# A change to a kernel

A Trainium2 kernel in raw Bass. Each change is traced through the code before it is run; then its result is given, and at the end why.

## The inputs

From the reference program:

~~~python
D_MODEL = 1024
BATCH = 1
SEQ = 1024
DEPTH = 1
HEAD_DIM = 64
ATTN_HEADS = 8
ATTN_W = ATTN_HEADS * HEAD_DIM
CONV_W = 256
MEM_HEADS = 4
MEM_W = MEM_HEADS * HEAD_DIM
MIX_W = ATTN_W + CONV_W + MEM_W
N_MEM = 256
DILATED_PATTERNS = ((128, 1), (512, 4), (2048, 16))
ROPE_THETA = 500000.0
ROT_DIM = HEAD_DIM // 4
CONV_K = 31
FFN_CONV_K = 3
D_FF = 2816
IN_COLS = 3 * ATTN_W + 2 * CONV_W + MEM_W
SPLITS = (ATTN_W, 2 * ATTN_W, 3 * ATTN_W, 3 * ATTN_W + 2 * CONV_W)
NORM_EPS = 1e-6
NEG_INF = -1e30
GRID_W = 64
CTX_LEN = 256
ROPE_THETA_2 = 10000.0
F32 = jnp.float32
A_HEADS = 4
A_QK = HEAD_DIM
A_V = 2 * HEAD_DIM
A_QBLOCK = 128
B_HEADS = 4
B_DK = HEAD_DIM // 2
B_DV = HEAD_DIM
B_GATE_RANK = 16
B_GATE_TAU = 16.0
B_CHUNK = 64
C_HEADS = 4
C_DH = HEAD_DIM
NA_ROWS = 8
NA_COLS = 16
A_WIDTH = A_HEADS * A_V
B_WIDTH = B_HEADS * B_DV
C_WIDTH = C_HEADS * C_DH
MIX_WIDTH = A_WIDTH + B_WIDTH + C_WIDTH
IN_WIDTH = sum(IN_SIZES)
N_GROUPS = 4
EXPERTS_PER_GROUP = 8
TOP_K = 2
def setup_inputs(seed=0):
    out = dict(first_inputs(seed))
    for name, value in second_inputs(seed + 1).items():
        if name != "x":
            out[name + "_2"] = value
    return out
def setup_inputs(seed=0):
    import zlib
    import numpy as np
    out = dict(_drawn_inputs(seed))
    spreads = {}
    factors = {'mix_norm_g': 5.757,
     'mem_norm_g': 8.0,
     'q_norm_g': 8.0,
     'k_norm_g': 8.0,
     'mq_norm_g': 8.0,
     'mk_norm_g': 8.0,
     'conv_dw_b': 4.134,
     'conv_ln_g': 5.199,
     'conv_ln_b': 6.263,
     'ffn_norm_g': 3.53,
     'ffn_dw_b': 3.458,
     'b_mod_2': 2.802,
     'norm1_g_2': 8.0,
     'norm2_g_2': 5.651,
     'diff_lambda_2': 4.728,
     'diff_sub_g_2': 43.133,
     'gla_w_decay_2': 3.892,
     'gla_b_decay_2': 8.0,
     'gla_norm_g_2': 8.0,
     'na_rel_bias_2': 64.0,
     'b_router_group_2': 8.0,
     'b_router_expert_2': 27.761,
     'final_g_2': 8.823}
    for name, (base, spread) in spreads.items():
        noise = np.random.default_rng([zlib.crc32(name.encode()), seed]).standard_normal(out[name].shape)
        drawn = base * np.exp(spread * noise) if base else spread * noise
        out[name] = jnp.asarray(drawn.astype(out[name].dtype))
    for name, factor in factors.items():
        out[name] = (out[name] * factor).astype(out[name].dtype)
    return out
~~~

## The kernel

This version passes the check below. Parts that the changes do not touch are left out, as marked.

~~~python
from contextlib import ExitStack
import numpy as np
import concourse.bass as bass
from concourse import mybir
F32 = mybir.dt.float32
I32 = mybir.dt.int32
U32 = mybir.dt.uint32
U8 = mybir.dt.uint8
ACT = mybir.ActivationFunctionType
ALU = mybir.AluOpType
AX = mybir.AxisListType
P = 128
T = 1024
# ... lines 14 to 21 left out
BANK = 512
# ... lines 23 to 57 left out
def chunks(n, size=BANK):
    return [(a, min(size, n - a)) for a in range(0, n, size)]
# ... lines 60 to 83 left out
def attention(nc, tag, cst, pairs, q, keys, v, KT, diff=None, scratch=None, ahead=None):
    out = q
    tiles = T // P
    I = pairs * tiles
# ... lines 88 to 92 left out
    NP = 3
# ... lines 94 to 102 left out
    with Phase(nc, tag) as ph:
# ... lines 104 to 108 left out
        PT = 2
# ... lines 110 to 125 left out
        with nc.Block() as block:
# ... lines 127 to 188 left out
            def _(act):
# ... lines 190 to 194 left out
                def keep(i, g):
                    t, j = i % tiles, i * ng + g
                    if i % 4 == 0 and i // 4 >= PT and g == 0:
                        act.wait_ge(o_ready, i // 4 - PT + 1)
                    act.wait_ge(t_ready, j + 1)
                    to = groups[g]
                    cuts = [y for y in range(len(to) + 1) if y in (0, len(to)) or to[y][1] != to[y - 1][1] + 1]
                    for a, b in zip(cuts, cuts[1:]):
                        ins = nc.scalar.activation(
                            probT[i // 4 % PT][:, to[a][0], to[a][1]:to[a][1] + b - a, t % 4 * P:(t % 4 + 1) * P],
                            t_banks[j % 2][:, a * P:b * P].rearrange("p (x n) -> p x n", n=P), ACT.Copy)
                    ins.then_inc(t_free, 1)
# ... lines 207 to 215 left out
            def _(dve):
                st = Steps(dve, step)
                V = nc.vector
                def top(i, u):
                    m, t = i // tiles, i % tiles
                    if u == 0:
                        dve.wait_ge(s_ready, i + 1)
                        if i >= NP:
                            dve.wait_ge(t_ready, (i - NP + 1) * ng)
# ... lines 225 to 256 left out
def dilated_attention(nc, din, cst, pairs, q, k, v, y_dram, y_filled):
    out = q
    tiles = T // P
    I = pairs * tiles
    NP, PT = 3, 2
    parts = ([("class", c, x) for x in range(2) for c in range(4)] + [("near", t, t % tiles) for t in range(5)])
    with Phase(nc, "a1") as ph:
# ... lines 264 to 281 left out
        with nc.Block() as block:
# ... lines 283 to 361 left out
            def _(act):
# ... lines 363 to 367 left out
                def keep(i, u):
                    if i % 4 == 0 and i // 4 >= PT and u == 0:
                        act.wait_ge(o_ready, i // 4 - PT + 1)
                    act.wait_ge(t_ready, 2 * i + u + 1)
                    nc.scalar.activation(probT[:, i // 4 % PT, u, i % 4, :], t_ps[:, u, :], ACT.Copy).then_inc(t_free, 1)
                nc.scalar.activation(ends[:, :, 0:64], q[:, :, T - 64:T], ACT.Copy).then_inc(joined, 1)
                nc.scalar.activation(ends[:, :, 64:P], q[:, :, 0:64], ACT.Copy).then_inc(joined, 1)
# ... lines 375 to 383 left out
            def _(dve):
                st = Steps(dve, step)
                V = nc.vector
                def top(i, u):
                    t = i % tiles
                    if u == 0:
                        dve.wait_ge(s_ready, i + 1)
                        if i >= NP:
                            dve.wait_ge(t_ready, 2 * (i - NP + 1))
# ... lines 393 to 430 left out
def near_attention(nc, din, cst, q, k, kx, v2, vn, bias, bias_in, scratch, ahead, other, other_den, gain):
    out, v = q, v2[:, :, 512:768]
    pairs, tiles = 2, T // P
    heads, NB_ = 4, bias.shape[1]
    pieces = [(m, x) for m in range(heads) for x in range(2)]
    I = pairs * tiles
    NP, PT, NK = 3, 2, 5 * P
    first_key = (0, 8, 24, 32)
    parts = [("ctx", 3, 0)] + [("near", c, x) for c in range(4) for x in range(3)] + [("ctx", 4, 1)]
    with Phase(nc, "an") as ph:
# ... lines 441 to 455 left out
        with nc.Block() as block:
# ... lines 457 to 474 left out
            def _(pe):
# ... lines 476 to 532 left out
                def spread(p):
                    pe.wait_ge(widened, p + 1)
                    if p:
                        pe.wait_ge(normed, p)
                    for t in range(4):
                        mm = nc.tensor.transpose(n_ps[:, t * P:(t + 1) * P], sq[:, p, t * P:(t + 1) * P], cst["ident"])
                    mm.then_inc(spread_ready, 1)
# ... lines 540 to 555 left out
            def _(act):
                def place(m, R):
                    nc.scalar.activation(qn[:, m, R].rearrange("p c (a b) -> p c a b", b=16),
                                         q[:, m, R * BANK:(R + 1) * BANK].rearrange("p (a c b) -> p c a b", c=4, b=16),
                                         ACT.Copy, scale=SCALE).then_inc(placed_q, 1)
# ... lines 561 to 565 left out
                def keep(i, g):
                    if i % 4 == 0 and i // 4 >= PT and g == 0:
                        act.wait_ge(o_ready, i // 4 - PT + 1)
                    act.wait_ge(t_ready, 3 * i + g + 1)
                    b = i // 4 % PT
                    if g < 2:
                        ins = nc.scalar.activation(probT[:, b, g, i % 4, 0:4 * P], t_ps[:, (3 * i + g) % 2, :], ACT.Copy)
                    else:
                        ins = nc.scalar.activation(probT[:, b, :, i % 4, 4 * P:5 * P],
                                                   t_ps[:, (3 * i + g) % 2, 0:2 * P].rearrange("p (u n) -> p u n", u=2), ACT.Copy)
                    ins.then_inc(t_free, 1)
# ... lines 577 to 598 left out
            def _(dve):
                st = Steps(dve, step)
                V = nc.vector
                def top(i, u):
                    dve.wait_ge(s_ready, 2 * i + u + 1)
                    if u == 0:
# ... lines 605 to 607 left out
                        if i >= NP:
                            dve.wait_ge(t_ready, 3 * (i - NP + 1))
# ... lines 610 to 655 left out
                        finish(i - 8)
                    if i % 4 == 3 and i >= 4:
                        result(i // 4 - 1)
# ... lines 659 to 667 stand in the diff
    J = {name: j for j, name in enumerate(tiles)}
    wide_items = ["rstd", "q0", "q1", "mrstd", "q2", "q3", "k0", "k1", "k2", "k3", "mean", "var", "m0", "m1", "km"]
    S_no = {name: j for j, name in enumerate(wide_items)}
    row_items = ["tok", "q", "mtok", "k", "m", "km"]
    M_no = {name: j for j, name in enumerate(row_items)}
    half = 15
    with Phase(nc, tag) as ph:
        KQ = KD // 2
        w = ph.sb("w", [P, 9, KQ, P])
        sums = {"s4": w[:, 8], "s2": big20[:, 0:BANK].rearrange("p (k n) -> p k n", k=KQ),
                "s3": big20[:, BANK:2 * BANK].rearrange("p (k n) -> p k n", k=KQ)}
# ... lines 679 to 696 left out
        cos, sin = ph.sb("cos", [P, T]), ph.sb("sin", [P, T])
        acc = ph.ps("acc", [P, 2, T])
        S = ph.ps("S", [P, T])
        M = ph.ps("M", [P, T])
        posi = proj[:, 10, :].bitcast(I32)
        ang, turns, red = proj[:, 11, :], proj[:, 12, :], proj[:, 13, :]
# ... lines 703 to 706 left out
        w_ready = [ph.sem(f"w_ready{u}") for u in range(4)]
        product_done, copied, added, weights_added, tokens_added = (ph.sem(x) for x in (
            "product_done", "copied", "added", "weights_added", "tokens_added"))
# ... lines 710 to 713 left out
        x_squared, sum_added, scaled, tile_done, dve_kept, act_kept, S_ready, S_free, M_ready, M_free = (ph.sem(s) for s in (
            "x_squared", "sum_added", "scaled", "tile_done", "dve_kept", "act_kept", "S_ready", "S_free", "M_ready", "M_free"))
        tok_root, tok_ready, rstd_ready, reduced, sin_done, gated, conved, centred, ln_squared, ln_root, ln_done = (
            ph.sem(s) for s in ("tok_root", "tok_ready", "rstd_ready", "reduced", "sin_done", "gated", "conved", "centred",
                                "ln_squared", "ln_root", "ln_done"))
        squared, summed, rooted, inverted, heads_ready, step = (ph.sem(s) for s in (
            "squared", "summed", "rooted", "inverted", "heads_ready", "step"))
        mem_squared, mem_summed, mem_scaled, mtok_root, mtok_ready, mrstd_ready = (ph.sem(s) for s in (
            "mem_squared", "mem_summed", "mem_scaled", "mtok_root", "mtok_ready", "mrstd_ready"))
# ... lines 723 to 729 stand in the diff
            else:
                eng.wait_ge(dve_kept, j + 1 - sum(kept_by_act[:j + 1]))
        head_tiles = [("q", i) for i in range(4)] + [("k", i) for i in range(4)] + [("m", i) for i in range(2)]
# ... lines 733 to 739 stand in the diff
            return acc[:].rearrange("p a n -> p (a n)")[:, m % 4 * BANK:(m % 4 + 1) * BANK]
        def wait_released(eng, m):
            p, y = divmod(m, NK)
            if y:
                eng.wait_ge(added, NK * p + (0, 1, 2, 3, 5, 6, 7)[y])
            else:
                eng.wait_ge(copied, p + 1)
        def head_x(b, i):
            return km[:, i, :] if b == "km" else proj[:, 4 + H_no[b, i], :]
        with nc.Block() as block:
            @block.sync
            def _(sp):
                def load_w(place, src):
                    sp.dma_start(w[:, 2 * place:2 * place + 2].rearrange("p s k n -> p (s k) n"),
                                 src.rearrange("a p (k n) -> p (a k) n", k=KD)).then_inc(w_ready[place], 16)
                def load_tile(j):
# ... lines 756 to 768 stand in the diff
                    if k == 0:
                        load_tile(0)
# ... lines 771 to 780 stand in the diff
                    load_w(2 + i, din["w_km"][i:i + 1])
                last = NK * (NP - 1)
                sp.wait_ge(product_done, last + KINDS.index("s2_t2") + 1)
                for k in range(KQ):
                    sp.dma_start(wv[:, k, :], din["w_v"][:, k, :]).then_inc(wv_in[k], 16)
                sp.wait_ge(product_done, last + KINDS.index("s3_t3") + 1)
                for k in range(KQ, KD):
                    sp.dma_start(wv[:, k, :], din["w_v"][:, k, :]).then_inc(wv_in[k], 16)
                sp.wait_ge(product_done, last + KINDS.index("s1_t1") + 1)
                sp.dma_start(wvm[:], din["w_vm"]).then_inc(wvm_in, 16)
                for b in range(2):
# ... lines 792 to 794 left out
                    for i in range(4):
                        for u in range(2):
                            x = proj[64 * u:64 * u + 16, 4 + 4 * b + i, :]
# ... lines 798 to 802 left out
                    for i in range(4):
                        for u in range(2):
                            o = 32 * i + 16 * u
                            sp.dma_start(proj[64 * u:64 * u + 16, 4 + 4 * b + i, :], turned[o:o + 16, b, :]).then_inc(
                                packed_out, 16)
                sp.wait_ge(packed_out, 16 * 16)
# ... lines 809 to 815 stand in the diff
                    if j in (14, 15):
                        wait_released(pe, NK * NP - (3 if j == 14 else 1))
                    elif j >= 2:
                        wait_kept(pe, j - 2)
                def product(p, kind):
                    m = NK * p + KINDS.index(kind)
# ... lines 822 to 831 stand in the diff
                    left, right = kind.split("_")
                    if right in token_sums_of:
                        pe.wait_ge(tokens_added, int(right[1]))
                    rhs = token_sums_of[right] if right in token_sums_of else {"b11": b11, "b21": b21, "b22": b22}[right]
                    for k in range(KQ):
                        mm = nc.tensor.matmul(bank(m), quarter(p, left)[:, k, :], rhs[:, k, :], start=(k == 0), stop=(k == KQ - 1))
                    mm.then_inc(product_done, 1)
                def columns(j, parts, between=None):
                    begin(j)
                    wj = w[:, 2 * (j % 12 if j >= 12 else j):][:, 0:2].rearrange("p s k n -> p (s k) n")
                    src = n if tiles[j][0] == "p" else memn
                    for y, (a, width) in enumerate(parts):
                        if y and between:
                            between()
                        for k in range(KD):
                            mm = nc.tensor.matmul(acc[:, j % 2, a:a + width], wj[:, k, :], src[:, k, a:a + width],
                                                  start=(k == 0), stop=(k == KD - 1))
                    mm.then_inc(tile_done, 1)
                def first():
# ... lines 851 to 856 left out
                    mm.then_inc(tile_done, 1)
                def rows(j):
# ... lines 859 to 868 left out
                    mm.then_inc(tile_done, 1)
# ... lines 870 to 885 left out
                def head_sums(b, i):
                    count, width = {"q": (4, T), "k": (4, T), "m": (2, T), "km": (2, NMEM)}[b]
                    if i == 0:
                        item(pe, b, M_no, M_free)
                    pe.wait_ge(squared, H_no[b, i] + 1)
                    for a, wd in chunks(width):
                        g = a // 16
                        mm = nc.tensor.matmul(M[g:g + 2 * count, a:a + wd], window[:, most - 2 * i:most - 2 * i + 2 * count],
                                              sq[:, H_no[b, i] % 2, a:a + wd], start=(i == 0), stop=(i == count - 1))
                    mm.then_inc(summed, 1)
                def spread(name):
                    b, i = name[:-1], int(name[-1])
                    pe.wait_ge(inverted, {"q": 1, "k": 2, "m": 3}[b])
                    rows_ = 4 if b == "m" else 8
                    item(pe, name, S_no, S_free)
                    for a in (0, BANK):
                        g = a // 16
                        mine = heads[g:g + rows_, 2 * i:2 * i + 2, :].rearrange("p a b -> p (a b)")
                        mm = nc.tensor.matmul(S[:, a:a + BANK], mine, roots[g:g + rows_, {"q": 0, "k": 1, "m": 0}[b], :],
                                              start=True, stop=True)
                    mm.then_inc(S_ready, 1)
# ... lines 907 to 909 left out
                token_sums("tok", ssum, TT)
                def spread_rstd():
# ... lines 912 to 919 stand in the diff
                def memory_sums():
                    pe.wait_ge(mem_summed, 1)
                    token_sums("mtok", msum, 2)
# ... lines 923 to 933 stand in the diff
                        for item_ in between.get((p, y), ()):
                            item_()
                pe.wait_ge(mem_scaled, KD)
                columns(14, chunks(NMEM))
                spread("q2")
                columns(15, chunks(NMEM))
                head_sums("m", 0)
                spread("q3")
                rows(16)
                head_sums("m", 1)
                spread("k0")
                rows(17)
                spread("k1")
# ... lines 947 to 968 left out
            def _(act):
# ... lines 970 to 994 left out
                def keep_rows(j):
                    kind, t = tiles[j]
                    act.wait_ge(tile_done, tile_no(j))
                    if kind == "v":
                        nc.scalar.activation(v[:, t, :], acc[:, j % 2, 0:BANK], ACT.Copy,
                                             scale=tok[:, t:t + 1]).then_inc(act_kept, 1)
                    else:
                        nc.scalar.activation(vm[:, t, :], acc[:, j % 2, 0:NMEM], ACT.Copy,
# ... lines 1003 to 1011 left out
                act.sem_inc(M_free, 1)
                act.wait_ge(S_ready, S_no["rstd"] + 1)
# ... lines 1014 to 1039 stand in the diff
                act.wait_ge(M_ready, 2)
# ... lines 1041 to 1047 stand in the diff
                act.wait_ge(S_ready, S_no["mrstd"] + 1)
                nc.scalar.activation(mrstd[:], S[:, 0:NMEM], ACT.Copy).then_inc(mrstd_ready, 1)
                act.wait_ge(mrstd_ready, 1)
# ... lines 1051 to 1058 left out
                def square_conv():
                    act.wait_ge(product_done, NK * NP)
# ... lines 1061 to 1082 left out
            def _(dve):
                st = Steps(dve, step)
                V = nc.vector
                def keep(j):
                    kind, c = tiles[j]
                    dve.wait_ge(tile_done, tile_no(j))
                    if kind == "p":
                        V.tensor_tensor(proj[:, c, :], acc[:, j % 2, :], rstd[:], ALU.mult).then_inc(dve_kept, 1)
                    else:
                        V.tensor_tensor(km[:, c, :], acc[:, j % 2, 0:NMEM], mrstd[:], ALU.mult).then_inc(dve_kept, 1)
                def gate(c):
                    dve.wait_ge(gated, c + 1)
                    st.done(V.tensor_tensor(a_[:, c, :], a_[:, c, :], g_[:, c, :], ALU.mult))
                    st.done(V.tensor_scalar(conv[:, c, :], a_[:, c, :], taps[:, c, half:half + 1], taps_b[:, c:c + 1],
                                            ALU.mult, ALU.add))
# ... lines 1098 to 1107 left out
                def tables(j):
                    MAGIC = 12582912.0
                    C1, C2 = 6.28125, 2 * np.pi - 6.28125
                    C2a = float(np.float32(np.round(C2 * 2 ** 20) / 2 ** 20))
                    C3 = float(np.float32(2 * np.pi - C1 - C2a))
                    quarter = (0.0, 0.25)[j]
                    if j == 0:
                        dve.wait_ge(pos_in, 16)
                        st.done(V.tensor_copy(ang, posi))
                        st.done(V.tensor_scalar(ang, ang, cst["freq"], None, ALU.mult))
                    else:
                        dve.wait_ge(sin_done, 1)
                    st.done(V.tensor_scalar(turns, ang, 1 / (2 * np.pi), quarter, ALU.mult, ALU.add))
                    st.done(V.tensor_scalar(turns, turns, MAGIC, None, ALU.add))
                    st.done(V.tensor_scalar(turns, turns, MAGIC, None, ALU.subtract))
                    for C in (C1, C2a, C3):
                        st.done(V.scalar_tensor_tensor(out=red, in0=turns, scalar=-C, in1=ang if C == C1 else red,
                                                       op0=ALU.mult, op1=ALU.add))
                    st.done(V.tensor_scalar(red, red, quarter * 2 * np.pi, 3.1415925, ALU.add, ALU.min))
                    V.tensor_scalar(red, red, -3.1415925, None, ALU.max).then_inc(reduced, 1)
                def invert(b):
                    dve.wait_ge(rooted, {"q": 1, "k": 2, "m": 3, "km": 4}[b])
                    if b == "km":
                        V.reciprocal(kroots[:], kroots[:]).then_inc(inverted, 1)
                        return
                    r = roots[0:36 if b == "m" else 40, {"q": 0, "k": 1, "m": 0}[b], :]
                    V.reciprocal(r, r).then_inc(inverted, 1)
                def norm(b, i):
                    dve.wait_ge(S_ready, S_no["km" if b == "km" else f"{b}{i}"] + 1)
                    gain = vecs["mk_g"][:, i:i + 1] if b == "km" else vecs["q_g"][:, H_no[b, i]:H_no[b, i] + 1]
                    x = head_x(b, i)
                    src = S[:, i * BANK:i * BANK + NMEM] if b == "km" else S[:]
                    ins = V.scalar_tensor_tensor(out=x, in0=src, scalar=gain, in1=x, op0=ALU.mult, op1=ALU.mult)
                    ins.then_inc(normed, 1)
                    dve.wait_ge(normed, H_no[b, i] + 1)
                    if b != "km" or i == 1:
                        dve.sem_inc(S_free, 1)
# ... lines 1145 to 1170 left out
                B11, B12, B21, B22 = b11, b12, b21, b22
                t1, t2, t3, t4 = (token_sums_of[x] for x in ("t1", "t2", "t3", "t4"))
                def weight_sum(p, name):
# ... lines 1174 to 1180 stand in the diff
                    elif name == "s1":
                        dve.wait_ge(weights_added, 4 * p + 1)
                        V.tensor_tensor(s1, a21, a22, ALU.add).then_inc(weights_added, 1)
                    elif name == "s2":
                        if p:
                            dve.wait_ge(product_done, NK * (p - 1) + KINDS.index("s2_t2") + 1)
                        dve.wait_ge(weights_added, 4 * p + 2)
                        V.tensor_tensor(sums["s2"], s1, a11, ALU.subtract).then_inc(weights_added, 1)
                    else:
                        if p:
                            dve.wait_ge(product_done, NK * p)
                        dve.wait_ge(weights_added, 4 * p + 3)
                        V.tensor_tensor(sums["s4"], a12, sums["s2"], ALU.subtract).then_inc(weights_added, 1)
                def assemble(p, step_):
                    c0, c1 = pairs[p]
# ... lines 1196 to 1198 left out
                    def add(out, old, kind):
                        dve.wait_ge(product_done, before + KINDS.index(kind) + 1)
                        V.tensor_tensor(out, old, bank(before + KINDS.index(kind)), ALU.add).then_inc(added, 1)
                    def scale(c):
                        V.tensor_tensor(proj[:, c, :], proj[:, c, :], rstd[:], ALU.mult).then_inc(dve_kept, 1)
                    if step_ == 0:
                        dve.wait_ge(copied, p + 1)
                        add(u2, p1, "s2_t2")
                    elif step_ == 1:
                        add(p1, p1, "a12_b21")
                    elif step_ == 2:
                        dve.wait_ge(added, before + 1)
                        add(u3, u2, "s3_t3")
                    elif step_ == 3:
                        dve.wait_ge(added, before + 3)
                        add(proj[:, c1, hi], u3, "s1_t1")
                        add(u2, u2, "s1_t1")
                    elif step_ == 4:
                        add(u3, u3, "a22_t4")
                        dve.wait_ge(added, before + 6)
                        scale(c1)
                    else:
                        dve.wait_ge(added, before + 5)
# ... lines 1222 to 1234 stand in the diff
                        count -= y - x
                        conv_at[1] = y
                def pair(p, taps, extra=()):
                    more = p + 1 < NP
                    extra = dict(extra)
                    def slot(i):
                        taps_of(taps[i])
# ... lines 1242 to 1261 left out
                def memory():
# ... lines 1263 to 1265 left out
                def memory_gain():
# ... lines 1267 to 1269 left out
                def memory_root():
# ... lines 1271 to 1273 left out
                                    mtok[:].unsqueeze(2).broadcast_to([P, 2, P]), ALU.mult).then_inc(mtok_ready, 1)
                V.tensor_tensor(t1, B12, B11, ALU.subtract).then_inc(tokens_added, 1)
                dve.wait_ge(tokens_added, 1)
# ... lines 1277 to 1300 stand in the diff
                norm("q", 2)
                keep(15)
                taps_of(1)
                norm("q", 3)
                taps_of(2)
                norm("k", 0)
                taps_of(2)
                norm("k", 1)
                taps_of(3)
                norm("k", 2)
                taps_of(60 - 30 * conv_at[0] - conv_at[1])
                norm("k", 3)
                invert("m")
# ... lines 1314 to 1319 left out
                dve.wait_ge(sin_done, 2)
# ... lines 1321 to 1332 left out
def mid(nc, din, vecs, cst, h, hidden, po, V, w_down, down_ready, x_back, h_dram, h_back):
# ... lines 1334 to 1339 left out
    with Phase(nc, tag) as ph:
# ... lines 1341 to 1377 left out
        def wait_kept(eng, p):
            if by_act[p]:
                eng.wait_ge(act_kept, sum(by_act[:p + 1]))
            else:
                eng.wait_ge(dve_kept, p + 1 - sum(by_act[:p + 1]))
        def slot(x):
            return ring[:, pos[x] % 4, :]
        def product_done(i, j):
# ... lines 1386 to 1390 left out
        def bank(i, j):
            return banks[:, (7 * (i - 1) + j) % 8, :]
# ... lines 1393 to 1400 left out
        with nc.Block() as block:
            @block.sync
            def _(sp):
# ... lines 1404 to 1418 left out
                sp.wait_ge(done, product_done(n_up - 1, 2))
                sp.dma_start(w_down[:, 0:DQ], din["w_down"][0][:, 0:DQ]).then_inc(down_ready[0], 16)
                sp.dma_start(w_down[:, DQ:2 * DQ], din["w_down"][1][:, DQ:2 * DQ]).then_inc(down_ready[1], 16)
                sp.wait_ge(done, product_done(n_up - 1, 6))
                sp.dma_start(h[:], h_dram).then_inc(h_back, 16)
            @block.tensor
            def _(pe):
# ... lines 1426 to 1431 left out
                for m in range(n_po // 2):
                    for j in (2 * m, 2 * m + 1):
                        pe.wait_ge(wp_ready[j % 4], 16 * (j // 4 + 1))
                    s1, s2, s3, s4 = po_S[m % 2]
# ... lines 1436 to 1457 left out
                def spread():
                    begin(("rstd",))
                    pe.wait_ge(tok_inverted, 1)
                    for a in (0, BANK):
                        mm = nc.tensor.matmul(slot(("rstd",))[:, a:a + BANK], cst["ones"],
                                              diag.rearrange("p t n -> p (t n)")[:, a:a + BANK], start=True, stop=True)
                    mm.then_inc(rstd_ready, 1)
# ... lines 1465 to 1477 left out
                for i in range(1, n_up):
                    pe.wait_ge(up_ready[i % 2], 16 * (i // 2 + 1))
                    s1, s2, s3, s4 = wsum[i % 2]
# ... lines 1481 to 1496 left out
            def _(act):
                def keep_first(m):
                    act.wait_ge(po_done, 7 * m + 1)
                    nc.scalar.activation(po_P[m % 2], po_bank(m, 0), ACT.Copy).then_inc(po_first, 1)
# ... lines 1501 to 1513 left out
                nc.scalar.activation(rstd[:], slot(("rstd",)), ACT.Copy).then_inc(act_kept, 1)
                for i in range(n_up):
                    taps = up[:, i % 2, W:W + 8]
                    if i:
                        act.wait_ge(done, product_done(i, 0))
                        if i > 1:
                            act.wait_ge(product_kept, 6 * (i - 1))
                        nc.scalar.activation(p1, bank(i, 0), ACT.Copy).then_inc(p1_kept, 1)
# ... lines 1522 to 1534 left out
            def _(dve):
# ... lines 1536 to 1544 left out
                def po_sums(m):
                    s1, s2, s3, s4 = po_S[m % 2]
# ... lines 1547 to 1552 left out
                    V_.tensor_tensor(s4, A[0][1], s2, ALU.subtract).then_inc(po_wsum, 1)
# ... lines 1554 to 1602 left out
                def weight_sums(i):
                    s1, s2, s3, s4 = wsum[i % 2]
                    dve.wait_ge(up_ready[i % 2], 16 * (i // 2 + 1))
                    if i > 2:
                        dve.wait_ge(done, product_done(i - 2, 6))
# ... lines 1608 to 1610 left out
                    V_.tensor_tensor(s4, quarter(i, 0, 1), s2, ALU.subtract).then_inc(wsum_ready, 1)
                def assemble(i):
                    first, last = slice(0, BANK), slice(BANK, T)
                    def add(out, j, other, op=ALU.add):
                        dve.wait_ge(done, product_done(i, j))
# ... lines 1616 to 1653 left out
def down_and_in(nc, din, vecs, cst, h, hidden, V, down_ready, mod, gains, lam_out, pr, pc, v2, vr, h_dram, h_back):
# ... lines 1655 to 1658 left out
    LOW = 7
# ... lines 1660 to 1666 left out
    pairs = [(10, 11), (0, 1), (2, 3), (4, 5), (12, 13), (14, 15), (6, 16)]
    M = len(pairs)
    order = [8, 9] + [c for pair in pairs for c in pair] + [LOW]
    rows = [(0, t) for t in range(TR)] + [(1, t) for t in (TT, TT + 1)] + [(1, t) for t in range(TT)]
    prods = [("h", 8, 1), ("h", 9, 1), ("h", 8, 0), ("h", 9, 0)]
    for m, pair in enumerate(pairs):
# ... lines 1673 to 1683 left out
    with Phase(nc, tag) as ph:
# ... lines 1685 to 1706 left out
        cos, sin = c_rows[:, 0, :], c_rows[:, 1, :]
# ... lines 1708 to 1727 left out
        tok_ready, tok_root, tok_inverted, spread, scaled, normed = (ph.sem(s) for s in (
# ... lines 1729 to 1732 left out
        def wait_kept(eng, p):
            if by_dve[p]:
                eng.wait_ge(sum_kept, sum(by_dve[:p + 1]))
            else:
                eng.wait_ge(act_kept, p + 1 - sum(by_dve[:p + 1]))
        def wait_tile(eng, c):
            if c in (8, 9):
                wait_kept(eng, pos["h", c, 0])
            else:
                wait_kept(eng, pos["s", next(m for m, pair in enumerate(pairs) if c in pair), 6])
        def bank(x):
            return banks[:, (n_down + pos[x]) % NR, :]
# ... lines 1745 to 1752 left out
        with nc.Block() as block:
            @block.sync
            def _(sp):
# ... lines 1756 to 1830 left out
                sp.dma_start(cos, din["cos2"]).then_inc(trig_in, 16)
                sp.dma_start(sin, din["sin2"]).then_inc(trig_in, 16)
# ... lines 1833 to 1859 left out
            def _(pe):
# ... lines 1861 to 1875 left out
                def spread_half(x):
                    pe.wait_ge(tok_inverted, 2 - x)
                    nc.tensor.matmul(X[:, x, :], cst["ones"], diag[:, 4 * x:4 * x + 4, :].rearrange("p t n -> p (t n)"),
                                     start=True, stop=True).then_inc(spread, 1)
# ... lines 1880 to 1925 left out
                def half(c, x, at_k=None, then=None):
                    o = begin(("h", c, x))
                    if x == (0 if c == LOW else 1):
                        pe.wait_ge(q_ready[place(c)], 16 * (order.index(c) // 4 + 1))
# ... lines 1930 to 1949 left out
                def context_spread():
                    pe.wait_ge(tok_inverted, 3)
                    nc.tensor.matmul(X[:, 1, 0:NCTX], cst["ones"], cdiag.rearrange("p t n -> p (t n)"), start=True,
                                     stop=True).then_inc(spread, 1)
# ... lines 1954 to 1959 left out
                for m, (ca, cb) in enumerate(pairs):
                    for c in (ca, cb):
                        pe.wait_ge(q_ready[place(c)], 16 * (order.index(c) // 4 + 1))
                    s1, s2, s3, s4 = ([x[:, k, :] for k in range(4)] for x in wsum[m % 2])
# ... lines 1964 to 1994 left out
            def _(act):
# ... lines 1996 to 2009 left out
                def keep_half(c, x):
                    act.wait_ge(prod_done, pos["h", c, x] + 1)
                    nc.scalar.activation(pr[:, c, x * BANK:(x + 1) * BANK], bank(("h", c, x)), ACT.Copy).then_inc(act_kept, 1)
# ... lines 2013 to 2018 left out
                def gate(c):
                    wait_tile(act, c)
                    nc.scalar.activation(pr[:, c, :], pr[:, c, :], ACT.Silu)
# ... lines 2022 to 2081 left out
            def _(dve):
# ... lines 2083 to 2231 left out
                def weight_sums(m):
                    s1, s2, s3, s4 = wsum[m % 2]
# ... lines 2234 to 2290 left out
GR = BR // 32
# ... lines 2292 to 2301 left out
def gla_and_out(nc, tag, cst, vecs, din, h, h_dram, gate2, others, w, dec_in, wb, xb, pr, pc, rows, V):
# ... lines 2303 to 2308 left out
    out, gate = pr[:, 6:8, :], pr[:, 15:17, :]
    b_dec, gain = vecs["b_dec"], vecs["gla_g"]
    n_out = 2 * KD
    with Phase(nc, tag) as ph:
        z, e, keep_ = (V[:, x * 2 * W:(x + 1) * 2 * W].rearrange("p (a t) -> p a t", a=2) for x in range(3))
        pairs = [V[:, x * 2 * T:(x + 1) * 2 * T].rearrange("p (a t) -> p a t", a=2) for x in range(3)]
# ... lines 2315 to 2320 left out
        S = ph.sb("S", [P, 2, C, 4 * 64])
# ... lines 2322 to 2344 left out
        squared, summed, rooted, inverted, widened, spread, gated, normed = (ph.sem(s) for s in (
# ... lines 2346 to 2355 left out
        with nc.Block() as block:
# ... lines 2357 to 2485 left out
            def _(act):
# ... lines 2487 to 2507 left out
                def keep(n, units):
                    m = GLA_HALVES[n - 1]
                    for u in units:
                        act.wait_ge(unit_ready, 4 * n + u + 1)
                        kept_until(act, 4 * n + u - 4)
                        src = ring[u % 2].rearrange("p h (c t) -> p (h c) t", t=P)
                        for r in range(0, P, m):
                            to = r ^ m
                            ins = nc.scalar.activation(at_unit(u // 2, u % 2)[r:r + m, :, to:to + m],
                                                       src[r:r + m, :, to:to + m], ACT.Copy)
                        ins.then_inc(kept_act, 1)
# ... lines 2519 to 2549 left out
            def _(dve):
# ... lines 2551 to 2582 left out
                def keep(n, units):
                    if n in by_act:
                        return
                    mask = cst["ident"] if n == 0 else masks[:, n - 1, :]
                    mask = mask.unsqueeze(1).broadcast_to([P, 8, P])
                    for u in units:
                        dve.wait_ge(unit_ready, 4 * n + u + 1)
                        src = ring[u % 2].rearrange("p h (c t) -> p (h c) t", t=P)
                        dst = at_unit(u // 2, u % 2)
                        if n == 0:
                            ins = V_.scalar_tensor_tensor(out=dst, in0=src, scalar=2.0, in1=mask, op0=ALU.mult, op1=ALU.mult)
                        else:
                            kept_until(dve, 4 * n + u - 4)
                            ins = V_.copy_predicated(dst, mask, src)
                        ins.then_inc(kept_dve, 1)
# ... lines 2598 to 2682 left out
def route(nc, tag, cst, vecs, din, h, mixed, wb, big, V, mod, a2, r, h2_dram, wu, u_ready, xb, x_ready):
# ... lines 2684 to 2687 left out
    with Phase(nc, tag) as ph:
        spread = big[:, 0, :].rearrange("p (k n) -> p k n", k=KD)
# ... lines 2690 to 2700 left out
        lg, pen, le, cand, both, cumx = (carve(TT, x) for x in (36, E_, E_, E_, E_, E_))
# ... lines 2702 to 2704 left out
        c1, low, pg = (carve(TT) for _ in range(3))
# ... lines 2706 to 2714 left out
        S = ph.ps("S", [P, 2, BANK])
# ... lines 2716 to 2813 left out
                nc.tensor.matmul(pre_ps, cst["before"], both.rearrange("p t e -> p (t e)"), start=True, stop=False)
# ... lines 2815 to 3278 left out
                st.done(nc.vector.tensor_tensor(r["gate"][:, 1], r["gate"][:, 0], top, ALU.mult))
# ... lines 3280 to 3312 left out
def experts_block(nc, din, cst, vecs, h, h_dram, mod, a2, big, pc, vr, V, w_o2, dec_in, y_dram, y_filled, out, stack):
    with ExitStack() as outer:
        def keep(name, shape, dt=F32):
            return outer.enter_context(nc.sbuf_tensor(name, shape, dt))
# ... lines 3317 to 3341 left out
    before = np.triu(np.ones((P, P)), 1).astype(f)
# ... lines 3343 to 3368 left out
def program(nc, din, out, upto=99):
    small, tables = constants()
    with ExitStack() as ctx:
# ... lines 3372 to 3392 left out
        with ExitStack() as stack:
# ... lines 3394 to 3396 left out
            proj, conv = big[:, 0:14, :], big[:, 14:16, :]
# ... lines 3398 to 3433 left out
def lay_out(x):
# ... lines 3435 to 3441 left out
    small, tables = constants()
    w_in = x["w_in"][0]
# ... lines 3444 to 3453 left out
         "w_in": wtiles(np.concatenate([w_in[:, 1536:2048], w_in[:, 0:1024], w_in[:, 2048:2304]], axis=1)),
# ... lines 3455 to 3463 left out
def more(x, d, v, tables, col, wtiles, wrows):
# ... lines 3465 to 3499 left out
    order = [c * BANK + g * P + i for g in range(GR) for c in range(2) for i in range(P)]
# ... lines 3501 to 3520 left out
    din = {k: nc.dram_tensor(f"in_{k}", a.shape, mybir.dt.from_np(a.dtype), kind="ExternalInput").ap()
           for k, a in arrays.items()}
# ... lines 3523 to 3527 left out
~~~

## The check

Each version is built for the chip and then run in the instruction-level simulator with its race detector on. The run must end, and the outputs must be finite and agree with the reference within bounds. A version can fail by a data race, a semaphore race, a deadlock, NaN or inf, wrong values, a read of memory that it has not written, or a refusal by the build. The simulator fills memory that was never written with NaN and refuses most reads of bytes that still belong to an earlier tile.

## Change 1, to the kernel above

~~~diff
--- before.py
+++ after.py
@@ -659,9 +659,9 @@
                 result(I // 4 - 1)
 def front(nc, din, cst, pack, vec, vecs, n, proj, conv, km, v, vm, big20, spare):
     tag = "f1"
-    pairs = [(4 + 2 * i, 5 + 2 * i) for i in range(5)]
+    pairs = [(1, 3)] + [(4 + 2 * i, 5 + 2 * i) for i in range(5)]
     NP = len(pairs)
-    order = [0, 2, 1, 3] + [c for c0, c1 in pairs for c in (c1, c0)]
+    order = [0, 2] + [c for c0, c1 in pairs for c in (c1, c0)]
     KINDS = ("a11_b11", "s2_t2", "a12_b21", "s3_t3", "s1_t1", "a22_t4", "s4_b22")
     NK = len(KINDS)
     tiles = [("p", c) for c in order] + [("km", 0), ("km", 1), ("vm", 0), ("vm", 1)] + [("v", t) for t in range(TT)]
@@ -723,7 +723,7 @@
         normed, packed_in, turned_ready, packed_out = (ph.sem(s) for s in ("normed", "packed_in", "turned_ready", "packed_out"))
         kept_by_act = [name[0] in ("v", "vm") for name in tiles]
         def tile_no(j):
-            return j + 1 if j < 4 else j + 1 - 2 * NP
+            return j + 1 if j < 2 else j + 1 - 2 * NP
         def wait_kept(eng, j):
             if kept_by_act[j]:
                 eng.wait_ge(act_kept, sum(kept_by_act[:j + 1]))
@@ -733,7 +733,7 @@
         sq_order = head_tiles + [("km", 0), ("km", 1)]
         H_no = {name: i for i, name in enumerate(sq_order)}
         def quarter(p, name):
-            u = 4 * (p % 2)
+            u = 4 * ((p + 1) % 2)
             return {"a11": w[:, u], "a12": w[:, u + 1], "a21": w[:, u + 2], "s1": w[:, u + 2], "a22": w[:, u + 3]}.get(
                 name, sums.get(name))
         def bank(m):
@@ -756,13 +756,13 @@
                     c = tiles[j][1]
                     load_w(j, din["w_in"][c:c + 1])
                 def load_pair(p):
-                    if p < 2:
-                        sp.wait_ge(tile_done, 2 * p + 2)
-                    else:
+                    if p == 1:
+                        sp.wait_ge(tile_done, 2)
+                    elif p:
                         sp.wait_ge(product_done, NK * (p - 1))
                     for i in range(2):
                         c = pairs[p][i]
-                        load_w(2 * (p % 2) + i, din["w_in"][c:c + 1])
+                        load_w(2 * ((p + 1) % 2) + i, din["w_in"][c:c + 1])
                 sp.dma_start(vec[:], din["vec"]).then_inc(vec_in, 16)
                 for k in range(KD):
                     sp.dma_start(n[:, k, :], din["x"][:, k, :]).then_inc(x_in[k], 16)
@@ -771,10 +771,9 @@
                 sp.dma_start(pack[:], din["pack"]).then_inc(pack_in, 16)
                 load_tile(1)
                 sp.dma_start(posi, din["positions"].partition_broadcast(P)).then_inc(pos_in, 16)
-                load_tile(2)
-                load_tile(3)
+                load_pair(0)
                 sp.dma_start(memn[:], din["mem"]).then_inc(mem_in, 16)
-                for p in range(NP):
+                for p in range(1, NP):
                     load_pair(p)
                 sp.wait_ge(product_done, NK * (NP - 1))
                 for i in range(2):
@@ -809,7 +808,7 @@
             @block.tensor
             def _(pe):
                 def begin(j):
-                    if j < 4:
+                    if j < 2:
                         pe.wait_ge(w_ready[j], 16)
                     elif j < 16:
                         pe.wait_ge(w_ready[j - 12], 16 * 4)
@@ -822,10 +821,10 @@
                     if m >= 4:
                         wait_released(pe, m - 4)
                     elif m in (0, 2):
-                        wait_kept(pe, 2 + m // 2)
+                        wait_kept(pe, m // 2)
                     if kind == "a11_b11":
                         for i in range(2):
-                            pe.wait_ge(w_ready[2 * (p % 2) + i], 16 * (p // 2 + 2))
+                            pe.wait_ge(w_ready[2 * ((p + 1) % 2) + i], 16 * ((p + 1) // 2 + 1))
                     sum_of = {"s3_t3": 1, "s1_t1": 2, "s2_t2": 3, "s4_b22": 4}.get(kind)
                     if sum_of:
                         pe.wait_ge(weights_added, 4 * p + sum_of)
@@ -912,8 +911,6 @@
                     pe.wait_ge(tok_ready, 1)
                     wide_sum("rstd", cst["ones"], [diag[:].rearrange("p t n -> p (t n)")])
                 columns(1, chunks(T), spread_rstd)
-                for j in range(2, 4):
-                    columns(j, chunks(T))
                 def spread_mrstd():
                     pe.wait_ge(mtok_ready, 1)
                     wide_sum("mrstd", cst["ones"], [diag[:, 0:2, :].rearrange("p t n -> p (t n)")], NMEM)
@@ -923,11 +920,11 @@
                 def first_spread():
                     pe.wait_ge(heads_ready, 1)
                     spread("q0")
-                between = {(1, 3): [lambda: head_sums("q", 0)], (1, 5): [lambda: head_sums("q", 1)],
-                           (2, 3): [lambda: head_sums("q", 2)], (2, 5): [lambda: head_sums("q", 3)],
-                           (3, 2): [memory_sums], (3, 3): [lambda: head_sums("k", 0)], (3, 5): [lambda: head_sums("k", 1)],
-                           (4, 0): [first_spread], (4, 3): [lambda: head_sums("k", 2), lambda: spread("q1")],
-                           (4, 5): [lambda: head_sums("k", 3)], (4, 6): [spread_mrstd]}
+                between = {(2, 3): [lambda: head_sums("q", 0)], (2, 5): [lambda: head_sums("q", 1)],
+                           (3, 3): [lambda: head_sums("q", 2)], (3, 5): [lambda: head_sums("q", 3)],
+                           (4, 2): [memory_sums], (4, 3): [lambda: head_sums("k", 0)], (4, 5): [lambda: head_sums("k", 1)],
+                           (5, 0): [first_spread], (5, 3): [lambda: head_sums("k", 2), lambda: spread("q1")],
+                           (5, 5): [lambda: head_sums("k", 3)], (5, 6): [spread_mrstd]}
                 for p in range(NP):
                     for y, kind in enumerate(KINDS):
                         product(p, kind)
@@ -1014,26 +1011,31 @@
                 nc.scalar.activation(rstd[:], S[:], ACT.Copy).then_inc(rstd_ready, 1)
                 act.wait_ge(rstd_ready, 1)
                 act.sem_inc(S_free, 1)
-                for j, table in enumerate((sin, cos)):
-                    act.wait_ge(reduced, j + 1)
-                    nc.scalar.activation(table[:], red, ACT.Sin).then_inc(sin_done, 1)
-                for c in range(2):
+                def copy(p):
+                    act.wait_ge(product_done, NK * p + 1)
+                    nc.scalar.activation(proj[:, pairs[p][0], 0:BANK], bank(NK * p), ACT.Copy).then_inc(copied, 1)
+                def gate_of(c):
                     wait_kept(act, J["p", 2 + c])
                     nc.scalar.activation(g_[:, c, :], g_[:, c, :], ACT.Sigmoid).then_inc(gated, 1)
+                def sine(j):
+                    act.wait_ge(reduced, j + 1)
+                    nc.scalar.activation((sin, cos)[j][:], red, ACT.Sin).then_inc(sin_done, 1)
+                gate_of(0)
+                copy(0)
+                sine(0)
+                gate_of(1)
+                copy(1)
+                sine(1)
                 act.wait_ge(mem_in, 16)
                 nc.scalar.activation(lnsq.rearrange("p a n -> p (a n)"), memn[:].rearrange("p k n -> p (k n)"),
                                      ACT.Square).then_inc(mem_squared, 1)
-                def copy(p):
-                    act.wait_ge(product_done, NK * p + 1)
-                    nc.scalar.activation(proj[:, pairs[p][0], 0:BANK], bank(NK * p), ACT.Copy).then_inc(copied, 1)
-                copy(0)
-                copy(1)
+                copy(2)
                 square("q", 0)
                 square("q", 1)
-                copy(2)
+                copy(3)
                 square("q", 2)
                 square("q", 3)
-                copy(3)
+                copy(4)
                 root("q")
                 square("k", 0)
                 square("k", 1)
@@ -1041,7 +1043,7 @@
                 nc.scalar.activation(mtok[:], M[:, 0:2], ACT.Sqrt, bias=cst["eps"], scale=1.0 / D).then_inc(mtok_root, 1)
                 act.wait_ge(mtok_root, 1)
                 act.sem_inc(M_free, 1)
-                copy(4)
+                copy(5)
                 square("k", 2)
                 square("k", 3)
                 root("k")
@@ -1174,7 +1176,7 @@
                     a11, a12, a21, a22, s1 = (quarter(p, x) for x in ("a11", "a12", "a21", "a22", "s1"))
                     if name == "s3":
                         for i in range(2):
-                            dve.wait_ge(w_ready[2 * (p % 2) + i], 16 * (p // 2 + 2))
+                            dve.wait_ge(w_ready[2 * ((p + 1) % 2) + i], 16 * ((p + 1) // 2 + 1))
                         if p:
                             dve.wait_ge(product_done, NK * (p - 1) + KINDS.index("s3_t3") + 1)
                         V.tensor_tensor(sums["s3"], a11, a21, ALU.subtract).then_inc(weights_added, 1)
@@ -1222,13 +1224,13 @@
                         add(u2, u2, "s4_b22")
                         dve.wait_ge(added, before + 7)
                         scale(c0)
-                conv_at = [0, 0]
+                conv_at = [-1, 30]
                 def taps_of(count):
                     while count:
                         c, x = conv_at
                         if x == 30:
-                            gate(1)
-                            conv_at[:] = [1, 0]
+                            gate(c + 1)
+                            conv_at[:] = [c + 1, 0]
                             continue
                         y = min(x + count, 30)
                         convolve(c, x, y)
@@ -1277,24 +1279,18 @@
                 V.tensor_tensor(t2, B22, t1, ALU.subtract).then_inc(tokens_added, 1)
                 V.tensor_tensor(t3, B22, B12, ALU.subtract).then_inc(tokens_added, 1)
                 dve.wait_ge(tokens_added, 2)
+                for x in ("s3", "s1", "s2", "s4"):
+                    weight_sum(0, x)
                 dve.wait_ge(rstd_ready, 1)
                 keep(0)
                 V.tensor_tensor(t4, B21, t2, ALU.subtract).then_inc(tokens_added, 1)
                 keep(1)
-                tables(0)
-                tables(1)
-                keep(2)
-                gate(0)
-                taps_of(3)
-                for x in ("s3", "s1", "s2", "s4"):
-                    weight_sum(0, x)
-                taps_of(2)
-                keep(3)
-                pair(0, (2, 2, 2, 1, 1), {1: [memory]})
-                pair(1, (2, 2, 2, 1, 1), {2: [memory_gain]})
-                pair(2, (2, 2, 2, 2, 1))
-                pair(3, (2, 2, 2, 2, 1), {0: [lambda: invert("q")], 3: [memory_root]})
-                pair(4, (2, 2, 2, 2, 1), {1: [lambda: norm("q", 0)], 3: [lambda: norm("q", 1)]})
+                pair(0, (1, 0, 2, 1, 1), {0: [lambda: tables(0)]})
+                pair(1, (1, 2, 1, 2, 1), {0: [lambda: tables(1)]})
+                pair(2, (2, 2, 2, 1, 1), {1: [memory]})
+                pair(3, (2, 2, 2, 1, 1), {2: [memory_gain]})
+                pair(4, (2, 2, 2, 2, 1), {0: [lambda: invert("q")], 3: [memory_root]})
+                pair(5, (2, 2, 2, 2, 1), {1: [lambda: norm("q", 0)], 3: [lambda: norm("q", 1)]})
                 dve.wait_ge(mrstd_ready, 1)
                 keep(14)
                 invert("k")
~~~

### Trace

1. Hunks in order.
   - `pairs` gains (1, 3). NP goes 5 to 6, `order` becomes [0, 2, 3, 1, 5, 4, ...], still 14 entries, so km stays at 14 and 15.
   - `tile_no`: threshold 4 to 2.
   - `quarter`: `w` places keyed by (p+1)%2.
   - `load_pair`: its waits and places. The SP body loads pair 0 instead of tiles 2 and 3.
   - `begin`: threshold 2. `product`: `wait_kept(pe, m // 2)` and new `w_ready` counts.
   - PE drops columns 2 and 3. The `between` keys shift by one pair.
   - ACT: `gate_of`, `sine` and `copy` are interleaved, with copies 0 to 5.
   - `weight_sum`: new `w_ready` counts. `conv_at` starts at [-1, 30].
   - DVE: weight sums move ahead of `rstd_ready`, tables go into pairs 0 and 1, and there are six pairs.

2. Do the weight places and counts agree? Places 0 and 1 receive tiles 0 and 1 (16), pair 1 (32), pair 3 (48), pair 5 (64). Places 2 and 3 receive pair 0 (16), pair 2 (32), pair 4 (48), km (64). The wait is `16 * ((p + 1) // 2 + 1)`: p=0 gives 16, p=1 gives 32, p=4 gives 48, p=5 gives 64. For km, `begin(14)` takes `w_ready[2]` at 64. All match.

3. Can a load overwrite weights still in use? Pair 1 waits `tile_done` 2, so columns 0 and 1 are finished. Pair 2 waits `product_done` 7, pair 5 waits 28, and km waits 35, each covering the preceding user of its place. The weight sums on DVE precede those products through `weights_added`. Pair 0 goes to places nothing used before.

4. `tile_no` and the keep counters. `tile_done` gets 1 and 2 from columns 0 and 1, then 3 from tile 14: 14+1-12 = 3. `dve_kept` gets keep(0), keep(1), then scale(c1), scale(c0) per pair, which matches order (3, 1), (5, 4), and so on.

5. Is gate(1) ordered after channel 1 is scaled? `gate_of(1)` waits J["p", 3] = 2, thus `dve_kept` 3, the scale of channel 3. Channel 1 is scaled as number 4, so `gated` 2 alone does not cover it. The taps run 5, 7, 8, 8 over pairs 0 to 3, which is 28, so gate(1) falls in pair 4. By then DVE has waited on later `added` values of its own, such as `dve.wait_ge(added, before + 1)` in pair 1, raised by adds after that scale on the same in-order queue. This closes it.

6. Does ACT cross-wait with DVE? ACT runs gate_of(0) (`dve_kept` 2), copy(0) (`product_done` 1), sine(0) (`reduced` 1, from pair 0), gate_of(1) (`dve_kept` 3, pair 0 step 4), copy(1) (`product_done` 8), then sine(1). DVE's pair 0 needs `gated` 1 and `copied` 1, both ahead of sine(0). tables(1) in pair 1 needs `sin_done` 1, already past. Pair 1 step 0 needs `copied` 2, which comes before sine(1). No cycle shows.

7. Table scratch: `ang`, `turns` and `red` sit in proj 11, 12 and 13, and `posi` in proj 10. The first pair writing there is pair 4 (10, 11). copy(4) comes on ACT after sine(1), and the tables end in pair 1. Clear. The weight sums now write big20[0:1024] before `rstd_ready`; whether earlier users alias those bytes is in lines left out.

8. PSUM at the start of the products. `acc` is four banks: first() fills banks 0 and 1, columns(1) fills 2 and 3. m=0 waits `wait_kept(pe, 0)` and m=2 waits `wait_kept(pe, 1)`. Both halves are read out before reuse. From m=4 on, `wait_released(pe, m - 4)` names the same bank, since `bank(m)` uses m % 4.

9. PSUM at the end, where the bank rotation meets km. Columns 14 writes `acc[:, 0, 0:256]`, which is bank 0 only; columns 15 writes bank 2. The unchanged line is `wait_released(pe, NK * NP - (3 if j == 14 else 1))`.
   - Formerly NK*NP = 35. Bank 0 was last used by m=32 = 35-3, and bank 2 by m=34 = 35-1. Exact.
   - Now NK*NP = 42. The last products are m=38 in bank 2, 39 in bank 3, 40 in bank 0, 41 in bank 1. Tile 14 waits release of m=39: divmod gives p=5, y=4, so `added` >= 35+5 = 40.
   - m=40 is y=5, `a22_t4`, in bank 0. It is released only by `added` 41, the step 4 line `add(u3, u3, "a22_t4")`, which reads bank(40).

   So tile 14's `start=True` matmul into bank 0 may begin once step 3's two `s1_t1` adds are done, while DVE still has to read bank 0. Tile 15 waits m=41, `added` 42, which covers m=38.

10. Does another PE wait before columns(14) supply `added` 41?
   - `mem_scaled` KD concerns the memory tokens. Its increments are in lines left out, but its gain stage is placed in pair 3.
   - `w_ready[2]` at 64 follows only `product_done` 35.
   - `head_sums("k", 3)` needs square k3, whose tile 11 belongs to pair 4.
   - `spread_mrstd` at (5, 6) needs `mtok_ready`, whose root is in pair 4. If `item` takes `S_free` by item number, mrstd is item 3 and needs three releases, the last from norm("q", 1), in slot 3 of pair 5.
   - Product m=41 waits release of m=37, `added` 38; m=40 waits m=36.

   `pair`'s body is left out, so slot 3's place against step 4 is not printed. With five slots and six steps it would naturally fall between steps 3 and 4, before the `a22_t4` read. No printed line orders that read before tile 14.

11. What follows if they meet? The PSUM page of the Trainium skill says a TensorE write and a VectorE read in the same bank and quadrant are not arbitrated and raise a collision, so they need a semaphore by bank. DVE waits `product_done` 41 before its read, but that lets PE proceed as well. If tile 14 writes first, u3 of the last pair would also take wrong numbers; the race detector would name the unordered pair.

12. Remaining places. The `between` shift keeps its relation to the ACT squares: q0 follows copy(2) and is summed at (2, 3); root("q") follows copy(4), with invert in pair 4 and the spread at (5, 0). Last-pair parity for `w` is unchanged, since p=5 uses places 0 and 1 as p=4 did before. Operands keep their engines and memories.

13. Weighing: waits, counts and places close except the km bank release, where 42 mod 4 differs from 35 mod 4 and the fixed offset 3 names bank 3 instead of bank 0. The forecast is a data race on PSUM bank 0 between tile 14's matmuls and the DVE read of `a22_t4` in the last pair. The remaining doubt is the unseen slot order, and the big20 aliasing would point to the same kind of failure.

Verdict before the run: it fails with a data race (chance of passing: 9 in 100).

### Result

The version failed with a data race.

~~~text
PsumBankConflict: PSUM bank conflict (core 0): PE WRITE(f1_acc) and the earlier DVE READ(f1_acc) both use PSUM bank 0, partitions 0-31, and nothing orders them: the earlier instruction is DVE instruction #184 and engine PE is only synchronized with DVE instructions through #183.
Prior Instruction I-1283 : DVE TensorTensor wait:S[f1_product_done]>=41 out=[dt.float32@big_set+13312:[[22528, 128], [1, 512]]] in=[dt.float32@big_set+13312:[[22528, 128], [1, 512]], dt.float32@f1_acc_set:[[2048, 128], [1, 512]]] op=AluOpType.add  update:S[f1_added]++1
Current Instruction I-538 :  PE Matmult wait:S[f1_added]>=40 out=[dt.float32@f1_acc_set:[[2048, 128], [1, 256]]] in=[dt.float32@f1_memn_set:[[2048, 128], [1, 256]], dt.float32@f1_w_set+2048:[[4608, 128], [1, 128]]] start_tensor_calc=True stop_tensor_calc=False tile_size=(128, 128) tile_position=(0, 0) 
~~~

## Trying a fix

Step 9 found this fault. The PE Matmult waiting `f1_added` >= 40 is tile 14's; DVE instruction #184, waiting `f1_product_done` >= 41, reads product 40 from PSUM bank 0. The new NP makes offset 3 name product 39; offset 2 names 40 and waits for `added` 41.

~~~diff
--- before.py
+++ after.py
@@ -814,5 +814,5 @@
                         pe.wait_ge(w_ready[j - 12], 16 * 4)
                     if j in (14, 15):
-                        wait_released(pe, NK * NP - (3 if j == 14 else 1))
+                        wait_released(pe, NK * NP - (2 if j == 14 else 1))
                     elif j >= 2:
                         wait_kept(pe, j - 2)
~~~

Product 40 is y = 5, so tile 14 now waits for `added` 35 + 6 = 41, raised by the read in question. Tile 15 keeps offset 1: its `added` 42 already covers product 38 in bank 2. DVE reaches `keep(14)` only after pair 5, so no new cycle shows. A later fault, hidden until now, in left-out lines is the main risk, and a small one. Chance of passing: 87 in 100.

The patched version passed the check.

The run confirms that offset 2 orders tile 14 after the bank 0 read, so the patch cures the fault, and no further one showed in the check; the patched version was not run on a chip. It gives up no part of the change. Offset 1 for tile 15 still names product 41, in bank 1: a longer wait than bank 2 needs, harmless, but likewise fixed to the old NP.

## Why change 1 failed

The rule, from the PSUM page of the Trainium skill, is that two engines on one bank and quadrant need an order; the page states that an overlap raises an error and corrupts reads, so a run on a chip would be harmed whenever the two accesses overlap. With NP = 5 there were 35 products, and offsets 3 and 1 named exactly 32 and 34, the last in banks 0 and 2.

The trace in hindsight. Step 9 decided it, with the right tile, bank, wait and reader. Step 10 is false in one number: "m=41 waits release of m=37, `added` 38". For m=37 the divmod is (5, 2), so the wait is `added` >= 37; the conclusion stands. Step 10's slot order and `item` guess rested on left-out lines; the message settles that no other wait ordered DVE's read before the matmul. Step 7's big20 aliasing was left open; the patched version keeps those moved weight sums, and no fault was reported there in the simulator.

To carry over. When a change alters the number of products rotating through PSUM banks, recompute each fixed offset from the end: find the last product in the bank about to be overwritten and check that the wait covers its reader.
